# Forget-gate attention, convolution, mixture of experts, retention, Fourier mixing and FFN

A Trainium2 kernel in Tile, and a series of changes to it. Each change is traced through the code, then its result is given.

The kernel processes 512 tokens of width 1024 on one core, and carries most matmul operands as F32R high and low parts that mm3 multiplies in three matmuls. Generators for independent stages are woven together, while Feed loads weights on the SP queue and splits them ahead of use in planned order. Tiles come from tagged pools, such as 35 slots of tag B and banks of PSUM, and the framework inserts the waits between engines from tile accesses. For the experts, n2 writes normalised rows to h2d, each expert gathers up to CAP of them by sidx, turns them with the tensor engine, and multiplies gate, up and down weights. Tokens beyond CAP are handled by a fallback loop under tc.If(nmost > CAP).

## The inputs

The reference program's inputs, by name, type and shape:

~~~text
x: float32 [1, 512, 1024]
p: float32 [1, 1, 512, 256]
attn_norm_g: float32 [1, 1024]
w_in: float32 [1, 1024, 5128]
b_f: float32 [1, 8]
q_norm_g: float32 [1, 64]
k_norm_g: float32 [1, 64]
conv_w: float32 [1, 3, 512]
w_out_att: float32 [1, 512, 1024]
w_out_conv: float32 [1, 512, 1024]
w_o: float32 [1, 1024, 1024]
ffn_norm_g: float32 [1, 1024]
w_rg: float32 [1, 1024, 4]
b_rg: float32 [1, 4]
w_re: float32 [1, 1024, 16]
b_re: float32 [1, 16]
w_gate: float32 [1, 16, 1024, 256]
w_up: float32 [1, 16, 1024, 256]
w_down: float32 [1, 16, 256, 1024]
ple_norm_g: float32 [1, 1024]
w_pg: float32 [1, 1024, 1024]
w_ple: float32 [1, 256, 1024]
c_2: float32 [1, 1024]
ctx_2: float32 [1, 256, 1024]
c_ctx_2: float32 [1024]
w_mod_2: float32 [1, 1024, 6144]
b_mod_2: float32 [1, 6144]
norm1_w_2: float32 [1, 1024]
w_in_2: float32 [1, 1024, 3584]
ret_decay_f_2: float32 [1, 8]
ret_decay_b_2: float32 [1, 8]
w_ret_out_2: float32 [1, 1024, 1024]
w_four_out_2: float32 [1, 512, 1024]
w_branch_gate_2: float32 [1, 1024, 2048]
b_branch_gate_2: float32 [1, 2048]
w_out_2: float32 [1, 1024, 1024]
norm2_w_2: float32 [1, 1024]
w_up_2: float32 [1, 1024, 5632]
conv_w_2: float32 [1, 3, 5632]
conv_b_2: float32 [1, 5632]
w_down_2: float32 [1, 2816, 1024]
final_norm_w_2: float32 [1024]
~~~

## The kernel

This version passes the check below. Parts that the changes do not touch are left out, as marked.

~~~python
from collections import deque
from contextlib import nullcontext
from itertools import chain, islice
import numpy as np
import concourse.bass as bass
import concourse.tile as tile
from concourse import mybir
from concourse._compat import with_exitstack
F32 = mybir.dt.float32
F32R = mybir.dt.float32r
BF16 = mybir.dt.bfloat16
I32 = mybir.dt.int32
AF = mybir.ActivationFunctionType
ALU = mybir.AluOpType
AX = mybir.AxisListType
PSUM = bass.MemoryType.PSUM
DRAM = bass.MemoryType.DRAM
P = 128
S = 512
D = 1024
NT = S // P
KT = D // P
EPS = 1e-6
CAP = 96
MORE = -(-(S - CAP) // CAP)
NEG = -1e30
DEEP = 3
R_F = 0.7
R_ATT0 = 0.33
A_ATT0 = -1.6
R_ATT = 0.5 * 4
R_G1 = 0.1
R_RET = 1.5 / 4
R_FOUR = 0.37
R_G2 = 0.15
C_LATE = 1
# ... lines 37 to 41 left out
def constants():
# ... lines 43 to 53 left out
    pos = np.stack([i + 1, 127 - i, 255 - i, 127 - i, 128 - i, i, i, 128 + i], 1)
    inv = 10000.0 ** (-np.arange(16, dtype=np.float64) / 16)
    inv = inv.astype(f).astype(np.float64)
    t = np.arange(S, dtype=np.float64)
    ang = np.concatenate([np.floor(t / 64)[:, None] * inv, (t % 64)[:, None] * inv], 1)
    ang = ang.astype(f).astype(np.float64)
    cs = np.stack([np.cos(ang), np.sin(ang)], 0).reshape(2, NT, P, 32)
    cs = cs.transpose(2, 0, 1, 3).reshape(P, -1)
    misc = np.concatenate([eye, iota, tok.reshape(P, -1), kio, ebase, pos, cs], 1)
    rel = i[None, :] - i[:, None]
    dec = np.concatenate([np.maximum(rel, 0), np.maximum(-rel, 0),
                          (rel >= 0).astype(float), (rel <= 0).astype(float)], 1)
    w128 = 2 * np.pi * np.outer(i, i) / 128
    dft1 = np.concatenate([np.cos(w128), np.sin(w128)], 1)
    once = np.concatenate([causal, tri, dec, dft1], 1)
    n = np.arange(S // 2)
    k = np.concatenate([2 * n, 2 * n + 1])
    w512 = 2 * np.pi * (np.outer(n, k) % S) / S
    dft2 = np.concatenate([np.cos(w512), -np.sin(w512)], 0) / 256.0
    return {
        "k_misc": np.ascontiguousarray(misc, dtype=f),
        "k_once": np.ascontiguousarray(once, dtype=f),
        "k_dft2": np.ascontiguousarray(dft2, dtype=f),
    }
MISC = {}
_o = 0
for _n, _w in (("eye", P), ("iota", P), ("tok", 8), ("kio", 4), ("ebase", 16), ("pos", 8),
               ("cos", NT * 32), ("sin", NT * 32)):
    MISC[_n] = (_o, _o + _w)
    _o += _w
MISC_W = _o
def weave(main, side, ratio, drain=True, acc=0.0):
    for _ in main:
        acc += ratio
# ... lines 88 to 91 left out
    if side is not None and drain:
        yield from side
def interleave(main, side, ratio, drain=True, acc=0.0):
    for _ in weave(main, side, ratio, drain, acc):
        pass
def run(gen, side=None, ratio=0.0, acc=0.0):
    interleave(gen, side, ratio, False, acc)
class Feed:
    def __init__(self, deep):
        self.deep, self.todo, self.done, self.no = deep, deque(), deque(), 0
    def plan(self, jobs):
        n = len(jobs)
        self.todo.extend(zip(range(self.no, self.no + n), jobs))
        self.no += n
        return deque(range(self.no - n, self.no))
    def take(self, nos, n=1, deep=None):
        while self.todo and len(self.done) < max(n, deep or self.deep):
            i, job = self.todo.popleft()
            self.done.append((i, job()))
        res = [self.done.popleft() for _ in range(n)]
        assert [i for i, _ in res] == [nos.popleft() for _ in range(n)]
        return [r for _, r in res]
@with_exitstack
def fused_blocks(ctx, tc, a, out, probe=None, upto=99):
# ... lines 116 to 119 left out
    cst = ctx.enter_context(tc.tile_pool(name="cst", bufs=1))
    big = ctx.enter_context(tc.tile_pool(name="big", bufs=6))
    mid = ctx.enter_context(tc.tile_pool(name="mid", bufs=5))
    unit = ctx.enter_context(tc.tile_pool(name="unit", bufs=35))
    tiny = ctx.enter_context(tc.tile_pool(name="tiny", bufs=12))
    wraw = ctx.enter_context(tc.tile_pool(name="wraw", bufs=3))
    whl = ctx.enter_context(tc.tile_pool(name="whl", bufs=4))
    psm = ctx.enter_context(tc.tile_pool(name="psm", bufs=4, space=PSUM))
    pss = ctx.enter_context(tc.tile_pool(name="pss", bufs=2, space=PSUM))
    pst = ctx.enter_context(tc.tile_pool(name="pst", bufs=2, space=PSUM))
    drm = ctx.enter_context(tc.tile_pool(name="drm", bufs=1, space=DRAM))
    def A(name, dt=F32):
        return big.tile([P, 2048], dt, tag="A", name=name)
    def T(name, dt=F32, w=1024):
        return mid.tile([P, w], dt, tag="T", name=name)
    def B(name, dt=F32, w=512):
        return unit.tile([P, w], dt, tag="B", name=name)
    def sm(name, w, dt=F32, parts=P):
        return tiny.tile([parts, w], dt, tag="s" if w <= 16 else "l", name=name)
    def pmm(name):
        return psm.tile([P, 512], F32, tag="mm", name=name)
    def psd(name):
        return pss.tile([P, 512], F32, tag="sd", name=name)
    def ptr(name):
        return pst.tile([P, 512], F32, tag="tp", name=name)
    def v3(ap, k):
        return ap.rearrange("p (k c) -> p k c", k=k)
    def bc(ap, shape):
        return ap.to_broadcast(shape)
    def split(src, hi, lo, eng=None):
        act.copy(hi, src)
        return (eng or dve).tensor_tensor(lo, src, hi.bitcast(F32), op=ALU.subtract)
    def new_hl():
        return [whl.tile([P, 1024], F32R, tag=u, name="w" + u) for u in ("hi", "lo")]
    def wsplit(src, n):
        hi, lo = new_hl()
        if len(src.shape) == 3:
            k = src.shape[1]
            split(src, v3(hi[:, :n], k), v3(lo[:, :n], k))
        else:
            split(src, hi[:, :n], lo[:, :n])
        return hi, lo
    def mm3(ps, x, y, first, last):
        pe.matmul(ps, x[0], y[0], start=first, stop=False)
        pe.matmul(ps, x[0], y[1], start=False, stop=False)
        pe.matmul(ps, x[1], y[0], start=False, stop=last)
    def wrows(w, c0, c1):
        return lambda kt, n: w[kt * P:(kt + n) * P, c0:c1].rearrange("(k p) c -> p k c", p=P)
    def new_raw(own=True):
        return wraw.tile([P, 2048], F32, tag="raw", name="raw") if own else A("raw_a")
# ... lines 170 to 176 left out
    def tok_gemm(acts, pieces, ktn, evac, nt=NT, last=0, pre=None):
# ... lines 178 to 182 left out
        raw = [pre]
        def load(i):
            kt, n, s, m = subs[i]
            if s == 0 and (i or pre is None):
                raw[0] = tok_raw(pieces, kt, n)
            return wsplit(raw[0][:, s * 512:(s + m) * 512], m * 512)
        nos = feed.plan([lambda i=i: load(i) for i in range(len(subs))])
        def steps():
            ps = [pmm("ps_tok") for _ in range(nt)]
            def mul(t, i, w):
                kt, n, s, m = subs[i]
                for j in range(m):
                    k = kt + s + j
                    mm3(ps[t], [v[:, t * P:(t + 1) * P] for v in acts[k]],
                        [v[:, j * 512:(j + 1) * 512] for v in w], k == 0, k == ktn - 1)
            for i in range(first):
                w, = feed.take(nos)
                for t in range(nt):
                    mul(t, i, w)
                    if i == len(subs) - 1:
                        evac(t, ps[t])
                    yield 1
            if last:
                ws = feed.take(nos, last)
                for t in range(nt):
                    for i, w in enumerate(ws):
                        mul(t, first + i, w)
                    evac(t, ps[t])
                    yield 1
        return steps()
    def feat_plan(pieces):
        rv = []
        def load(m):
            if m == 0:
                rv.append(v3(new_raw(), 8))
                for k0, n, off, wd, rows in pieces:
                    sp.dma_start(rv[0][:, k0:k0 + n, off:off + wd], rows(0, n))
            return [v3(u, 8) for u in wsplit(rv[0][:, :, m * P:(m + 1) * P], 1024)]
        return feed.plan([lambda m=m: load(m) for m in range(2)])
    def feat_step(nos, acts, name):
        w, = feed.take(nos)
        ps = pmm(name)
        yield from feat_mm(ps, w, acts)
        return ps
    def feat4(w, evac, acts):
        raw = [None]
        def load(i):
            q, s = divmod(i, 2)
            if s == 0:
                raw[0] = v3(new_raw(), 4)
                sp.dma_start(raw[0], wrows(w, q * 512, q * 512 + 512)(0, 4))
            return [v3(u, 4) for u in wsplit(raw[0][:, :, s * 256:(s + 1) * 256], 1024)]
        nos = feed.plan([lambda i=i: load(i) for i in range(4)])
        def steps():
            for i in range(4):
                ws, = feed.take(nos)
                for m in range(2):
                    ps = pmm("ps_f4")
                    yield from feat_mm(ps, [u[:, :, m * P:(m + 1) * P] for u in ws], acts)
                    evac(2 * i + m, ps)
        return steps()
    def keep(dst):
        def f(m, ps):
            o = B("kept")
            act.copy(o, ps)
            dst.append(o)
        return f
    def gate_merge(wcols, bias, acts, first, second, dst):
        nos = [feat_plan([(0, KT, 0, 256, wcols(i, mp * 256, mp * 256 + 256))]) for mp in range(4) for i in range(2)]
        def steps():
            for mp in range(4):
                for i, src in enumerate((first, second)):
                    for m in range(2):
                        f = 2 * mp + m
                        ps = yield from feat_step(nos[2 * mp + i], acts, "ps_gt")
                        g = B("gate")
                        act.activation(g, ps, AF.Sigmoid, bias=0.0 if bias is None else bias(8 * i + f))
                        dve.tensor_mul(src[f], src[f], g)
                        if i:
                            dve.tensor_add(src[f], src[f], first[f])
                            h, l = B("mg_hi", F32R), B("mg_lo", F32R)
                            split(src[f], h, l)
                            dst.append((h, l))
# ... lines 266 to 272 left out
    misc = cst.tile([P, MISC_W], F32, name="misc")
    def C(name):
        return misc[:, MISC[name][0]:MISC[name][1]]
    ident = C("eye")
    xA = [A("x0"), A("x1")]
    xin = a["x"][0]
    def load_x(dst, t):
        sp.dma_start(dst[t // 2][:, (t % 2) * D:(t % 2 + 1) * D], xin[t * P:(t + 1) * P, :])
    def rows_of(x2):
        return [x2[t // 2][:, (t % 2) * D:(t % 2 + 1) * D] for t in range(NT)]
    def bcast_row(name, row):
        g = T(name)
        sp.dma_start(g, row.partition_broadcast(P))
        return g
    mhalf = cst.tile([P, 16], F32, name="mhalf")
    dve.memset(mhalf, -0.5)
    one = cst.tile([P, 1], F32, name="one")
    dve.memset(one, 1.0)
    first_ss = [[cst.tile([P, 1], F32, name=f"first_ss{i}{t}") for t in range(NT)] for i in range(2)]
# ... lines 292 to 306 left out
    def first_half(which):
        return lambda t, x, ins=None: sq_sum(x[:, :D // 2], first_ss[which][t])
    def row_rstd(x, part=None):
        if part is None:
            return rsqrt(sq_sum(x), 1)
        return rsqrt(sq_sum(x[:, D // 2:]), 1, part)
    class NormT:
        def __init__(self, gain=None, keep=None, over=None, cols=None, on_act=(), on_dve=()):
            self.gain, self.cols, self.keep, self.on_act, self.on_dve = gain, cols, keep, on_act, on_dve
            if keep is not None:
                return
            if over is not None:
                self.hi, self.lo, self.acts = over.hi, over.lo, over.acts
                return
            self.hi = [A("nt_hi", F32R) for _ in range(2)]
            self.lo = [A("nt_lo", F32R) for _ in range(2)]
            self.acts = [(v3(self.hi[k // 4], 4)[:, k % 4, :], v3(self.lo[k // 4], 4)[:, k % 4, :])
                         for k in range(KT)]
        def behind(self, t, x, part, ins, then=None):
            if t:
                with tc.issue_after(ins.ins):
                    self.turn(t - 1, self.last)
                    if then is not None:
                        then(t - 1)
            self.last = self.do(t, x, part, t < NT - 1)
            if then is not None and t == NT - 1:
                then(t)
        def do(self, t, x, part=None, later=False):
            r = row_rstd(x, part)
            xs = []
            for h in range(2):
                xn = B("xn")
                c = slice(512 * h, 512 * h + 512)
                xs.append(xn)
                if self.cols is None:
                    u, g = [w.rearrange("t (p k) -> t k p", k=KT)[:, 4 * h:4 * h + 4, :] for w in (x, self.gain)]
                    dve.scalar_tensor_tensor(v3(xn, 4), u, r, g, op0=ALU.mult, op1=ALU.mult)
                elif h in self.on_dve:
                    dve.tensor_scalar(xn, x[:, c], r, None, op0=ALU.mult)
                else:
                    act.activation(xn, x[:, c], AF.Copy, scale=r)
                if self.keep is not None:
                    sp.dma_start(self.keep[t * P:(t + 1) * P, c], xn)
            if not later:
                self.turn(t, xs)
            return xs
        def turn(self, t, xs):
            self.tile = []
            for h, xn in enumerate(xs):
                pt = ptr("pt_n")
                for j in range(4):
# ... lines 358 to 391 left out
    g_attn = cst.tile([P, KT], F32, name="g_attn")
# ... lines 393 to 402 left out
    def qk_evac(which):
        def f(t, ps):
# ... lines 405 to 409 left out
            with tc.issue_after(s.ins):
                for scale in late:
                    scale()
            r = rsqrt(ss, 8)
            late[:] = [lambda: dve.tensor_tensor(v3(n, 8), v3(n, 8), bc(r[:, :, None], [P, 8, 64]), op=ALU.mult)]
            if t == NT - 1:
                late.pop()()
            qk[which][t] = n
        late = []
        return f
    vsp = []
    def v_evac(t, ps):
        if not vsp:
            vsp.extend((A("v_hi", F32R), A("v_lo", F32R)))
        split(ps, vsp[0][:, t * 512:(t + 1) * 512], vsp[1][:, t * 512:(t + 1) * 512])
    crow = [T(n, F32R) for n in ("c_pos", "c_one", "c_neg")]
    act.copy(crow[1][:8, :], bc(one[:8, :], [8, 1024]))
    crows = drm.tile([2, 8, 4, S], F32, name="crows")
    crows_dst = [[crows[0, :, 0:2]], [crows[0, :, 2:4], crows[1, :, 0:2]], [crows[1, :, 2:4]]]
    bf = cst.tile([8, 1], F32, name="bf")
    fw = B("fw", w=64)
    fwr = B("fwr", F32R, 128)
    gemm_q = tok_gemm(hT, w_q, KT, qk_evac(0), last=3, pre=raw0)
    gemm_k = tok_gemm(hT, w_k, KT, qk_evac(1), last=3)
    gemm_v = tok_gemm(hT, w_v, KT, v_evac)
# ... lines 435 to 456 left out
    colsA = cst.tile([P, P], F32, name="colsA")
    colsB = cst.tile([P, P], F32, name="colsB")
    silu_c = cst.tile([P, 16], F32, name="silu_c")
    gq = cst.tile([P, 2], F32, name="gq")
    def columns():
        for r, c in ((rowsA, colsA), (rowsB, colsB)):
            pt = ptr("pt_c")
            pe.transpose(pt[:, :P], r, ident)
            dve.tensor_copy(c, pt[:, :P])
        dve.tensor_scalar(gq[:, 0:1], colsA[:, 120:121], 0.125, None, op0=ALU.mult)
        dve.tensor_copy(gq[:, 1:2], colsA[:, 121:122])
        yield 1
    def cw2col(j, m):
        return colsA[:, 44 * j + m:44 * j + m + 1] if j < 2 else colsB[:, m:m + 1]
    def cb2col(m):
        return colsB[:, 44 + m:45 + m]
    def cw1col(j, m):
        return colsB[:, 88 + 4 * j + m:89 + 4 * j + m]
    def bgcol(m):
        return colsA[:, 88 + m:89 + m]
    once = T("once")
    sp.dma_start(once, a["k_once"])
    rw = B("rw", w=160)
    rwv = v3(rw, KT)
    sp.dma_start(rwv[:, :, 0:4], a["w_rg"][0].rearrange("(p k) c -> p k c", p=P))
    sp.dma_start(rwv[:, :, 4:20], a["w_re"][0].rearrange("(p k) c -> p k c", p=P))
    rwr = cst.tile([P, 320], F32R, name="rwr")
    split(rwv, *[rwr.rearrange("p (k s c) -> p s k c", k=KT, s=2)[:, i] for i in range(2)])
    rb = cst.tile([P, 20], F32, name="rb")
    sp.dma_start(rb[:, 0:4], a["b_rg"][0].partition_broadcast(P))
    sp.dma_start(rb[:, 4:20], a["b_re"][0].partition_broadcast(P))
    identb = cst.tile([P, P], BF16, name="identb")
    dve.tensor_copy(identb, ident)
    maskb = cst.tile([P, P], BF16, name="maskb")
    dve.tensor_copy(maskb, once[:, 0:128])
    trib = cst.tile([P, P], BF16, name="trib")
    dve.tensor_copy(trib, once[:, 128:256])
    onesb = cst.tile([P, P], BF16, name="onesb")
    dve.memset(onesb, 1.0)
    tokb = cst.tile([P, NT, 2], BF16, name="tokb")
    dve.tensor_copy(tokb, C("tok").rearrange("p (t j) -> p t j", t=NT))
    pick = cst.tile([P, 4], F32R, name="pick")
# ... lines 499 to 503 left out
    dft1 = [cst.tile([P, 256], F32R, name="dft1_hi"), cst.tile([P, 256], F32R, name="dft1_lo")]
    split(once[:, 768:1024], dft1[0], dft1[1])
    ed = cst.tile([P, 16], F32, name="ed")
    eneg = cst.tile([P, 16], F32, name="eneg")
    dec = cst.tile([P, 8, 8], F32, name="dec")
    g128 = cst.tile([P, 8], F32, name="g128")
    dmat = drm.tile([P, D], F32, name="dmat")
# ... lines 511 to 534 left out
    md = drm.tile([8, D], F32, name="md")
    w_mod = a["w_mod_2"][0]
    def mod_row(acc, bias, norm, dst):
        parts = []
        for n in range(2):
# ... lines 540 to 552 left out
    def md_cols(name, gain, shift):
# ... lines 554 to 558 left out
        cols = cst.tile([P, 16], F32, name=name)
        dve.tensor_copy(cols, pt[:, :16])
        return cols[:, :8], cols[:, 8:]
    def halves_of(row):
        return row.rearrange("(q c) -> q c", q=2)
# ... lines 564 to 619 left out
    def before_ffn():
        for b in (2, 3, 4, 5):
            yield from mod_block(b)
# ... lines 623 to 625 left out
    def kc_evac(t, ps):
        kcx.append(B("kc"))
        act.copy(kcx[t], ps)
# ... lines 629 to 639 left out
    def vc_evac(t, ps):
        h, l = B("vc_hi", F32R), B("vc_lo", F32R)
        split(ps, h, l)
        vcx[t].append((h, l))
# ... lines 644 to 652 left out
    def ctx_gemm(c):
        return tok_gemm(hcT, [(0, 512, wrows(w_in2, c, c + 512))], KT, kc_evac if c == 512 else vc_evac, 2)
    def forget_gate():
        psf = psd("ps_f")
        for k in range(KT):
            mm3(psf[:8, :], (fwr[:, k * 8:k * 8 + 8], fwr[:, 64 + k * 8:72 + k * 8]), hT[k], k == 0, k == KT - 1)
        z = B("z")
        dve.tensor_scalar(z[:8, :], psf[:8, :], bf, None, op0=ALU.add)
        az = B("az")
        dve.scalar_tensor_tensor(az[:8, :], z[:8, :], -1.0, z[:8, :], op0=ALU.mult, op1=ALU.max)
        act.activation(az[:8, :], az[:8, :], AF.Exp, scale=-1.0)
        act.activation(az[:8, :], az[:8, :], AF.Ln, bias=one[:8, :])
        dve.scalar_tensor_tensor(z[:8, :], z[:8, :], 0.0, az[:8, :], op0=ALU.min, op1=ALU.subtract)
        csum = B("csum")
        zero8 = B("zero8")
        dve.memset(zero8[:8, :], 0.0)
        dve.tensor_tensor_scan(csum[:8, :], z[:8, :], zero8[:8, :], 0.0, op0=ALU.add, op1=ALU.add)
        split(csum[:8, :], crow[0][:8, :512], crow[0][:8, 512:])
        act.mul(crow[2][:8, :], crow[0][:8, :].bitcast(F32), -1.0)
        for u, dsts in zip(crow, crows_dst):
            for d in dsts:
                sp.dma_start(d.rearrange("h i s -> h (i s)"), u[:8, :].bitcast(F32))
        yield 1
    interleave(gemm_k, chain(forget_gate(), columns()), R_F)
    head_ops = {}
    def qk_turn(hp):
        pts = []
        for w in range(2):
            pt = ptr("pt_qk")
            for t in range(NT):
                pe.transpose(pt[:, t * P:(t + 1) * P], qk[w][t][:, hp * P:(hp + 1) * P], ident)
            pts.append(pt)
        for j in range(2):
            h = 2 * hp + j
            r = slice(64 * j, 64 * j + 64)
            o = slice(64 - 64 * j, 128 - 64 * j)
            q, k = pts[0][r, :], pts[1][r, :]
            g = [gq[r, w:w + 1] for w in range(2)]
            qs, ks, q2, k2 = (B(n, F32R) for n in ("q_hl", "k_hh", "q_hc", "k_lc"))
            act.activation(qs[r, :], q, AF.Copy, scale=g[0])
            act.activation(ks[r, :], k, AF.Copy, scale=g[1])
            dve.scalar_tensor_tensor(qs[o, :], q, g[0], qs[r, :].bitcast(F32), op0=ALU.mult, op1=ALU.subtract)
            act.activation(q2[:64, :], q, AF.Copy, scale=g[0])
            act.activation(ks[o, :], k, AF.Copy, scale=g[1])
            dve.scalar_tensor_tensor(k2[:64, :], k, g[1], ks[r, :].bitcast(F32), op0=ALU.mult, op1=ALU.subtract)
            for i, dst in enumerate((q2, k2)):
                pool.dma_start(dst[64:68, :].bitcast(F32), crows[i, h])
            head_ops[h] = qs, ks, q2, k2
    yattT = []
    probs = {}
    def scores(h, qbs=range(4)):
        qs, ks, q2, k2 = head_ops[h]
        probs.setdefault(h, [])
        for qb in qbs:
            nk = (qb + 1) * P
            ps = psd("ps_s")
            pe.matmul(ps[:, :nk], qs[:, qb * P:nk], ks[:, :nk], start=True, stop=False)
            pe.matmul(ps[:, :nk], q2[:68, qb * P:nk], k2[:68, :nk], start=False, stop=False)
            pe.matmul(ps[:, qb * P:nk], identb, maskb, start=False, stop=True)
            nm = sm("nm", 1)
            dve.tensor_reduce(nm, ps[:, :nk], axis=AX.X, op=ALU.max, negate=True)
            pr = B("pr")
            rs = sm("rs", 1)
            act.activation(pr[:, :nk], ps[:, :nk], AF.Exp, bias=nm, accum_out=rs)
            rr = sm("rr", 1)
            dve.reciprocal(rr, rs)
            dve.tensor_scalar(pr[:, :nk], pr[:, :nk], rr, None, op0=ALU.mult)
            probs[h].append(pr)
    def values(h):
        hp, j = divmod(h, 2)
        rows = slice(64 * j, 64 * j + 64)
        if j == 0:
            yattT.append((B("ya_hi", F32R), B("ya_lo", F32R)))
        yh, yl = yattT[hp]
        pn = probs.pop(h)
        src = {}
        for kbs in ((0,), (1, 3), (2,)):
            pt = ptr("pt_p")
            off = 0
            for kb in kbs:
                for qb in range(kb, 4):
                    pe.transpose(pt[:, off:off + P], pn[qb][:, kb * P:(kb + 1) * P], ident)
                    off += P
            ph, pl = B("p_hi", F32R), B("p_lo", F32R)
            split(pt[:, :off], ph[:, :off], pl[:, :off])
            off = 0
            for kb in kbs:
                w = (4 - kb) * P
                src[kb] = [u[:, off:off + w] for u in (ph, pl)]
                off += w
        yield 1
        if h < 7:
            scores(h + 1, (0, 1))
        yield 1
        ps = psd("ps_y")
        for kb in range(4):
            v = [u[:, kb * 512 + hp * P:kb * 512 + (hp + 1) * P] for u in vsp]
            mm3(ps[:, kb * P:], v, src[kb], kb == 0, kb == 3)
        split(ps[rows, :], yh[rows, :], yl[rows, :])
        yield 1
        if h < 7:
            scores(h + 1, (2, 3))
        yield 1
    def attention_start():
        for hp in range(2):
            qk_turn(hp)
            if hp == 0:
                scores(0)
            yield 1
    def attention():
        for h in range(8):
            if h in (2, 4):
                qk_turn(h // 2 + 1)
            yield from values(h)
    yconvT = []
    def conv():
        c0 = {"b": 1544, "c": 2056, "u": 2568}
        nos = {(mp, s): feat_plan([(0, KT, 0, 256, wrows(w_in, c0[s] + mp * 256, c0[s] + mp * 256 + 256))])
               for mp in range(2) for s in "cub"}
        def steps():
            for mp in range(2):
                cc, y = [], []
                for m in range(2):
                    ps = yield from feat_step(nos[mp, "c"], hT, "ps_cc")
                    cc.append(B("cc"))
                    act.copy(cc[m], ps)
                for m in range(2):
                    ps = yield from feat_step(nos[mp, "u"], hT, "ps_cu")
                    u = cc[m]
                    dve.tensor_mul(u, u, ps)
                    f = mp * 2 + m
                    yy = B("yy")
                    dve.tensor_scalar(yy, u, cw1col(2, f), None, op0=ALU.mult)
                    for jj in (1, 0):
                        d = 2 - jj
                        dve.scalar_tensor_tensor(yy[:, d:], u[:, :S - d], cw1col(jj, f), yy[:, d:],
                                                 op0=ALU.mult, op1=ALU.add)
                    y.append(yy)
                for m in range(2):
                    ps = yield from feat_step(nos[mp, "b"], hT, "ps_cb")
                    dve.tensor_mul(y[m], y[m], ps)
                    h, l = B("yc_hi", F32R), B("yc_lo", F32R)
                    split(y[m], h, l)
                    yconvT.append((h, l))
        return steps()
# ... lines 798 to 810 left out
    X = rows_of(xA)
    g_ffn = bcast_row("g_ffn", a["ffn_norm_g"][0])
    h2d = drm.tile([S, D], F32, name="h2d")
    n2 = NormT(g_ffn, keep=h2d)
    def add_evac(n, after=None):
        def f(t, ps):
            xs = X[t][:, n * 512:(n + 1) * 512]
            ins = dve.tensor_add(xs, xs, ps)
            if after is not None:
                after(t, X[t], ins)
        return f
    yd = drm.tile([16 * CAP, D], F32, name="yd")
    wg, wu, wd = a["w_gate"][0], a["w_up"][0], a["w_down"][0]
    chunk_no = [0]
    def expert_raw():
        chunk_no[0] += 1
        return new_raw((chunk_no[0] - 1) % 7 > 3)
    def w8(w):
        return w.rearrange("(p k) c -> p (k c)", k=KT)
    class Expert:
        def __init__(self, e):
            self.e, self.raw, self.parts = e, [], None
        def weights(self):
            e = self.e
            for q in range(2):
                raw = expert_raw()
                for i, w in enumerate((wg, wu)):
                    sp.dma_start(raw[:, 1024 * i:1024 * i + 1024], w8(w[e])[:, 1024 * q:1024 * q + 1024])
                self.raw.append(raw)
        def weights_early(self):
            self.parts = []
            for q in range(4):
                for w in (wg, wu):
                    self.parts.append(B("early"))
                    sp.dma_start(self.parts[-1], w8(w[self.e])[:, 512 * q:512 * q + 512])
        def split_up(self, i):
            if self.parts is None:
                return wsplit(v3(self.raw[i // 2], 2)[:, :, (i % 2) * 512:(i % 2 + 1) * 512], 1024)
            hl = new_hl()
            for j in range(2):
                split(self.parts[2 * i + j], *[u[:, 512 * j:512 * j + 512] for u in hl])
            return hl
        def weights_down(self):
            raw = expert_raw()
            sp.dma_start(v3(raw, 2), wrows(wd[self.e], 0, D)(0, 2))
            self.raw.append(raw)
        def gather(self):
            e = self.e
            self.xg = T("xg")[:CAP, :]
            pool.indirect_dma_start(out=self.xg, out_offset=None, in_=h2d[:, :],
                                    in_offset=bass.IndirectOffsetOnAxis(ap=sidx[:, e:e + 1], axis=0))
        def turn_x(self):
            xg = self.xg
            self.xs = [[B("xgT_hi", F32R), B("xgT_lo", F32R)] for _ in range(2)]
            n = 4 * CAP
            for h in range(2):
                pt = ptr("pt_x")
                for j in range(4):
                    self.turned = pe.transpose(pt[:, j * CAP:(j + 1) * CAP],
                                               xg[:, (4 * h + j) * P:(4 * h + j + 1) * P], ident[:CAP, :CAP])
                self.ready = split(pt[:, :n], *[u[:, :n] for u in self.xs[h]])
        def plan_up(self):
            self.up_nos = feed.plan([lambda i=i: self.split_up(i) for i in range(4)])
        def plan_down(self):
            self.down_nos = feed.plan([lambda i=i: wsplit(self.raw[-1][:, i * 1024:(i + 1) * 1024], 1024)
                                       for i in range(2)])
        def up(self, half=None):
            ps = pmm("ps_gu")[:CAP, :]
            for i in range(4):
                if i == 2 and half is not None:
                    half()
                w, = feed.take(self.up_nos)
                for j in range(2):
                    k = 2 * i + j
                    mm3(v3(ps, 2), [u[:, k % 4 * CAP:(k % 4 + 1) * CAP] for u in self.xs[k // 4]],
                        [v3(v, 2)[:, :, j * 256:(j + 1) * 256] for v in w], k == 0, k == KT - 1)
            hid = B("hid")[:CAP, :256]
            act.activation(hid, ps[:, :256], AF.Silu)
            dve.tensor_mul(hid, hid, ps[:, 256:])
            self.hid = hid
        def turn(self):
            pt = ptr("pt_h")
# ... lines 893 to 896 left out
        def down(self):
            e, ht = self.e, self.ht
            w = feed.take(self.down_nos, 2)
            y = T("y")[:CAP, :]
            for n in range(2):
# ... lines 902 to 919 left out
    def route(t, x, ins):
        n2.behind(t, x, first_ss[0][t], ins, logits)
# ... lines 922 to 946 left out
    ge = cst.tile([P, NT, 4], F32, name="ge")
# ... lines 948 to 957 left out
    z2 = cst.tile([P, NT], F32, name="z2")
# ... lines 959 to 975 left out
    posv = v3(posm, NT)
    def slot_tokens(e0, n, base):
        oh = T("oh", BF16, NT * n * CAP)
        ohv = oh.rearrange("p (t e s) -> p t e s", t=NT, e=n)
# ... lines 980 to 994 left out
    sidx = cst.tile([CAP, 16], I32, name="sidx")
    def slots(e0, n):
        return dve.tensor_copy(sidx[:, e0:e0 + n], slot_tokens(e0, n, 0))
    begun = slots(0, 1)
    with tc.issue_after(begun.ins):
# ... lines 1000 to 1005 left out
        mosti = cst.tile([P, 1], I32, name="mosti")
# ... lines 1007 to 1010 left out
    def ple_plan():
        raw = []
        def load(k):
            if k == 0:
                raw.append(new_raw())
                sp.dma_start(v3(raw[0], 2), wrows(a["w_ple"][0], 0, D)(0, 2))
            return wsplit(raw[0][:, k * 1024:(k + 1) * 1024], 1024)
        nos = feed.plan([lambda k=k: load(k) for k in range(2)])
        def steps():
            w = feed.take(nos, 2)
            for n in range(2):
                for t in range(NT):
                    ps = pmm("ps_ple")
                    for k in range(2):
                        mm3(ps, [v[:, t * P:(t + 1) * P] for v in pT[k]],
                            [v[:, n * 512:n * 512 + 512] for v in w[k]], k == 0, k == 1)
                    ple[t, n] = B("ple")
                    act.copy(ple[t, n], ps)
                    yield 1
# ... lines 1030 to 1052 left out
    for e in range(16):
# ... lines 1054 to 1073 left out
        if e == 7:
            with tc.issue_after(ex[7].ready.ins):
# ... lines 1076 to 1083 left out
                gates = cst.tile([P, 2, NT], F32, name="gates")
                dve.tensor_mul(gates[:, 0, :], gv, rden)
                dve.tensor_mul(gates[:, 1, :], gates[:, 0, :], z2)
                trow = cst.tile([P, 2, NT], I32, name="trow")
                frow = cst.tile([P, 2, NT], I32, name="frow")
                fgate = cst.tile([P, 2, NT], F32, name="fgate")
# ... lines 1090 to 1116 left out
    yf = drm.tile([16 * MORE * CAP, D], F32, name="yf")
    fid = drm.tile([16 * MORE, CAP], I32, name="fid")
    nmost = nc.values_load(mosti[0:1, 0:1], min_val=0, max_val=S,
                           skip_runtime_bounds_check_because="a count of tokens")
    with tc.If(nmost > CAP):
# ... lines 1122 to 1129 left out
        with tc.For_i(0, 16 * MORE, 1) as q:
            ix = sm("fx", 1, I32)[:CAP, :]
            sp.dma_start(ix, fid[bass.ds(q, 1), :].rearrange("c p -> p c"))
            xg = T("fxg")[:CAP, :]
            pool.indirect_dma_start(out=xg, out_offset=None, in_=h2d[:, :],
                                    in_offset=bass.IndirectOffsetOnAxis(ap=ix[:, 0:1], axis=0))
            xT = T("fxT", w=KT * CAP)
            for h in range(2):
                pt = ptr("pt_fx")
                for j in range(4):
                    pe.transpose(pt[:, j * CAP:(j + 1) * CAP], xg[:, (4 * h + j) * P:(4 * h + j + 1) * P],
                                 ident[:CAP, :CAP])
                dve.tensor_copy(xT[:, 4 * CAP * h:4 * CAP * (h + 1)], pt[:, :4 * CAP])
            e = q // MORE
            w = [A("fwg"), A("fwu")]
            for i, src in enumerate((a["w_gate"], a["w_up"])):
                sp.dma_start(v3(w[i], KT), src[0, bass.ds(e, 1)].rearrange("o (p k) c -> p (o k) c", p=P))
            ps = pmm("ps_fgu")
            for i in range(2):
                for k in range(KT):
                    pe.matmul(ps[:CAP, 256 * i:256 * i + 256], xT[:, k * CAP:(k + 1) * CAP],
                              w[i][:, k * 256:(k + 1) * 256], start=k == 0, stop=k == KT - 1)
            hid = B("fhid")
# ... lines 1153 to 1181 left out
    def rows_at(r0):
        return lambda w, c0, c1: lambda kt, n: w[r0 + kt * P:r0 + (kt + n) * P, c0:c1].rearrange(
            "(k p) c -> p k c", p=P)
# ... lines 1185 to 1210 left out
        def steps():
            yield from qkv_steps
            for m in range(2):
                ps = yield from feat_step(gate_nos, h4, "ps_g")
                sg.append(B("sg2"))
                act.activation(sg[m], ps, AF.Silu)
        return steps()
    found = {}
    def fetch(t, i):
        found[t, i] = T("yg")
        pool.indirect_dma_start(out=found[t, i], out_offset=None, in_=yd[:, :],
                                in_offset=bass.IndirectOffsetOnAxis(ap=trow[:, i, t:t + 1], axis=0))
    def combine(t):
        for i in range(2):
            dve.scalar_tensor_tensor(X[t], found[t, i], gates[:, i, t:t + 1], X[t], op0=ALU.mult, op1=ALU.add)
        n3.do(t, X[t])
# ... lines 1227 to 1263 left out
    def ret_core(g):
        qkv, v, sg = groups.pop(g)
        c = g * P
        def rv(i, hh):
            return qkv[:, :, i * P + hh * 64:i * P + hh * 64 + 64]
        qkT = []
# ... lines 1270 to 1283 left out
    def ret_cores():
# ... lines 1285 to 1295 left out
        for o in o_heads:
# ... lines 1297 to 1299 left out
            yield 1
    def ret_head(hd, hh, rv, qkT, v, sg, dmh):
        tq, tk = B("tq"), B("tk")
        for tt, i in ((tq, 0), (tk, 1)):
# ... lines 1304 to 1374 left out
        for n in range(NT):
            c = slice(n * P, n * P + P)
            act.activation(on[:, c], on[:, c], AF.Identity, scale=rstd[:, n:n + 1], bias=nmr[:, n:n + 1])
        yield 1
        pt = ptr("pt_o")
# ... lines 1380 to 1382 left out
        o_heads.append(sg[hh])
        yield 1
    zT = []
    def fourier():
        nos = [feat_plan([(0, KT, 0, 256, wrows(w_in2, 3072 + mp * 256, 3328 + mp * 256))]) for mp in range(2)]
        raw = []
        def load(i):
            if i == 0:
                raw.append(new_raw())
                sp.dma_start(v3(raw[0], 4), a["k_dft2"].rearrange("(k p) c -> p k c", p=P))
            return wsplit(raw[0][:, i * 1024:(i + 1) * 1024], 1024)
        dft_nos = feed.plan([lambda i=i: load(i) for i in range(2)])
        def steps():
            fT, aT, w = [], {}, []
            def project():
                f = len(fT)
                ps = yield from feat_step(nos[f // 2], h4, "ps_f2")
                h, l = B("fT_hi", F32R), B("fT_lo", F32R)
                split(ps, h, l)
                fT.append((h, l))
            def along_dims(gp):
                for t in range(2):
                    ps = [pmm("ps_d1") for _ in range(2)]
                    for u in range(2):
                        for i in range(2):
                            x = [y[:, (t + 2 * u) * P:(t + 2 * u + 1) * P] for y in fT[2 * gp + i]]
                            mm3(ps[u][:, i * 256:i * 256 + 256], x, dft1, True, True)
                        yield 1
                    half = B("half")
                    act.copy(half, ps[0])
                    for o, op in enumerate((ALU.add, ALU.subtract)):
                        d = B("fold")
                        dve.tensor_tensor(d, half, ps[1], op=op)
                        if gp:
                            h, l = B("a_hi", F32R), B("a_lo", F32R)
                        else:
                            hl = T("a_hl", F32R)
                            h, l = hl[:, :512], hl[:, 512:]
                        split(d, h, l)
                        aT[gp, t, o] = (h, l)
            def along_rows(g):
                if not w:
                    w.extend(feed.take(dft_nos, 2))
                ps = pmm("ps_d2")
                c = g % 2 * 256
                for o in range(2):
                    for i in range(2):
                        for t in range(2):
                            mm3(ps[:, o * 256:o * 256 + 256], [u[:, c + i * P:c + i * P + P] for u in aT[g // 2, t, o]],
                                [u[:, t * 512 + o * 256:t * 512 + o * 256 + 256] for u in w[i]],
                                i + t == 0, i + t == 2)
                    yield 1
                h, l = B("z_hi", F32R), B("z_lo", F32R)
                split(v3(ps, 2), *[u.rearrange("p (k o) -> p o k", o=2) for u in (h, l)])
                zT.append((h, l))
            for part in (project(), project(), project(), along_dims(0), project(), along_dims(1),
                         along_rows(0), along_rows(1), along_rows(2), along_rows(3)):
                yield from part
        return steps()
    o_ret, o_four, mergedT = [], [], []
    def ret_out():
        nos = [feat_plan([(0, KT, 0, 256, wrows(a["w_ret_out_2"][0], mp * 256, mp * 256 + 256))]) for mp in range(4)]
        def steps():
            for m in range(8):
                ps = yield from feat_step(nos[m // 2], oT, "ps_ro")
                keep(o_ret)(m, ps)
        return steps()
# ... lines 1450 to 1478 left out
    HB = 11
    def ffn_up(m, hidT, toks=(slice(0, S),)):
        nos = feat_plan([(0, KT, 0, P, wrows(w_up, m * P, m * P + P)),
                         (0, KT, P, P, wrows(w_up, 2816 + m * P, 2944 + m * P))])
        def steps():
            ps = [None, None]
            if len(toks) > 1:
                w = feed.take(nos, 2)
                ps = [pmm("ps_up") for _ in range(2)]
                for tk in toks:
                    for i in range(2):
                        yield from feat_mm(ps[i][:, tk], w[i], [[u[:, tk] for u in x] for x in h2T])
            u = []
            for i in range(2):
                f = 22 * i + m
                if len(toks) == 1:
                    ps[i] = yield from feat_step(nos, h2T, "ps_up")
                y = B("up")
                act.activation(y, ps[i], AF.Identity, scale=cw2col(1, f), bias=cb2col(f))
                dve.scalar_tensor_tensor(y[:, 1:], ps[i][:, :S - 1], cw2col(0, f), y[:, 1:], op0=ALU.mult, op1=ALU.add)
                dve.scalar_tensor_tensor(y[:, :S - 1], ps[i][:, 1:], cw2col(2, f), y[:, :S - 1],
                                         op0=ALU.mult, op1=ALU.add)
                if i == 0:
                    act.activation(y, y, AF.Gelu_apprx_tanh)
                u.append(y)
            dve.tensor_mul(u[0], u[0], u[1])
            h, l = B("hid_hi", F32R), B("hid_lo", F32R)
            split(u[0], h, l)
            hidT.append((h, l))
        return steps()
    done = []
    def finish(t, x, ins):
# ... lines 1511 to 1518 left out
        r = row_rstd(x, first_ss[1][t])
        def scale():
            for h in range(2):
                c = slice(512 * h, 512 * h + 512)
# ... lines 1523 to 1554 left out
_INS = ['x', 'p', 'attn_norm_g', 'w_in', 'b_f', 'q_norm_g', 'k_norm_g', 'conv_w', 'w_out_att',
# ... lines 1556 to 1560 left out
_OUTS = [((1, 512, 1024), 'float32')]
def kernel(**inputs):
# ... lines 1563 to 1571 left out
    for name, v in host.items():
        arrays[f"in_{name}_dram"] = v
        args[name] = nc.dram_tensor(f"in_{name}_dram", v.shape, _mybir.dt.from_np(v.dtype), kind="ExternalInput").ap()
    shape, dtype = _OUTS[0]
    out = nc.dram_tensor("out_0_dram", shape, _mybir.dt.from_np(_np.dtype(dtype)), kind="ExternalOutput").ap()
# ... lines 1577 to 1581 left out
~~~

## The check

Each version is built for the chip and then run in the instruction-level simulator with its race detector on. The run must end, and the outputs must be finite and agree with the reference within bounds. A version can fail by a data race (a PSUM bank conflict among them), a semaphore race, a deadlock, NaN or inf, wrong values, a read of memory that it has not written, or a refusal by the build. The simulator fills memory that was never written with NaN and refuses most reads of bytes that still belong to an earlier tile. Tile gives a tile its slot at its first write; tiles of one tag take their slots in the order in which the code first writes them, while other ready work may be reordered; a deadlock over slots is found when the kernel is built.

## Change 1, to the kernel above

~~~diff
--- before.py
+++ after.py
@@ -882,8 +882,8 @@
                 w, = feed.take(self.up_nos)
                 for j in range(2):
                     k = 2 * i + j
-                    mm3(v3(ps, 2), [u[:, k % 4 * CAP:(k % 4 + 1) * CAP] for u in self.xs[k // 4]],
-                        [v3(v, 2)[:, :, j * 256:(j + 1) * 256] for v in w], k == 0, k == KT - 1)
+                    mm3(ps, [u[:, k % 4 * CAP:(k % 4 + 1) * CAP] for u in self.xs[k // 4]],
+                        [v[:, j * 512:(j + 1) * 512] for v in w], k == 0, k == KT - 1)
             hid = B("hid")[:CAP, :256]
             act.activation(hid, ps[:, :256], AF.Silu)
             dve.tensor_mul(hid, hid, ps[:, 256:])
~~~

The change makes Expert.up multiply each k against columns j * 512 to (j + 1) * 512 of the split weights and write ps as one run of 512 columns, where it used strided v3 views. Two things are to be checked: whether each 512-column block that split_up returns holds the gate and up columns of one k, and whether ps[:, :256] holds only gate sums when AF.Silu reads it.

weights puts `w8(w[e])` of the gate in columns 0 to 1023 of raw and of the up weights in 1024 to 2047, four k of 256 columns each. split_up takes `v3(self.raw[i // 2], 2)[:, :, (i % 2) * 512:(i % 2 + 1) * 512]`, so hi and lo hold gate 2i, gate 2i + 1, up 2i, up 2i + 1. The branch over parts copies the gate part to columns 0 to 511 and the up part to 512 to 1023, the same layout. Block j = 0 is therefore gate columns of two k and block j = 1 up columns of two k.

For j = 0, x of k = 2i adds its product with gate 2i to ps[:, :256] and with gate 2i + 1 to ps[:, 256:]. For j = 1, x of k = 2i + 1 adds up 2i to the first half and up 2i + 1 to the second. Only k == 0 starts the sum, so all eight k accumulate this way. The shapes fit, 512 columns into 512, and nothing refuses. AF.Silu reads a mixture of gate and up products, and hid is wrong for every expert.

Verdict: it gives wrong values.

Result: the version gave wrong values.

~~~text
output 0 (1, 512, 1024): relative error 4.119e-01 (under 2e-2 is asked for); farthest at (0, 95, 9): -2.051988363265991 for 2.5523486137390137
~~~

## Change 2, to the kernel above

~~~diff
--- before.py
+++ after.py
@@ -842,13 +842,13 @@
             for q in range(4):
                 for w in (wg, wu):
                     self.parts.append(B("early"))
-                    sp.dma_start(self.parts[-1], w8(w[self.e])[:, 512 * q:512 * q + 512])
+                    sp.dma_start(v3(self.parts[-1], 2), wrows(w[self.e], 0, 256)(2 * q, 2))
         def split_up(self, i):
             if self.parts is None:
-                return wsplit(v3(self.raw[i // 2], 2)[:, :, (i % 2) * 512:(i % 2 + 1) * 512], 1024)
+                return wsplit(self.raw[i // 2][:, (i % 2) * 1024:(i % 2 + 1) * 1024], 1024)
             hl = new_hl()
             for j in range(2):
-                split(self.parts[2 * i + j], *[u[:, 512 * j:512 * j + 512] for u in hl])
+                split(v3(self.parts[2 * i + j], 2), *[v3(u, 2)[:, :, 256 * j:256 * j + 256] for u in hl])
             return hl
         def weights_down(self):
             raw = expert_raw()
~~~

The change loads weights_early's parts through wrows with rows grouped (k p), and makes split_up return contiguous raw columns or parts interleaved per k. Two things are to be checked: whether both branches of split_up lay out columns as Expert.up's v3(v, 2) slices expect, and whether the weight rows in block k are the features that turn_x puts in block k of self.xs.

weights is unchanged: raw holds gate for four k in columns 0 to 1023, then up for the same four. The new slice `self.raw[i // 2][:, (i % 2) * 1024:(i % 2 + 1) * 1024]` is thus four gate blocks for even i and four up blocks for odd i. For i = 0, j = 0, `v3(v, 2)[:, :, j * 256:(j + 1) * 256]` picks gate 0 and gate 2 for x of k = 0, so ps[:, 256:] collects gate products. In the parts branch the columns run gate 2i, up 2i, gate 2i + 1, up 2i + 1, and the same slice picks two gate blocks for j = 0 and two up blocks for j = 1. Neither branch fits Expert.up.

There is a second fault. NormT.do writes h2d column 128k + p from feature 8p + k, and turn_x puts that feature on partition p of block k. `wrows(w[self.e], 0, 256)(2 * q, 2)` puts row 128k + p there, so block 0, partition 1 pairs feature 8 with row 1. The sums mix halves already, and the expert outputs are wrong.

Verdict: it gives wrong values.

Result: the version gave wrong values.

~~~text
output 0 (1, 512, 1024): relative error 4.178e-01 (under 2e-2 is asked for); farthest at (0, 189, 986): 1.2898682355880737 for -3.7979254722595215
~~~

## Change 3, to the kernel above

~~~diff
--- before.py
+++ after.py
@@ -339,8 +339,7 @@
                 c = slice(512 * h, 512 * h + 512)
                 xs.append(xn)
                 if self.cols is None:
-                    u, g = [w.rearrange("t (p k) -> t k p", k=KT)[:, 4 * h:4 * h + 4, :] for w in (x, self.gain)]
-                    dve.scalar_tensor_tensor(v3(xn, 4), u, r, g, op0=ALU.mult, op1=ALU.mult)
+                    dve.scalar_tensor_tensor(xn, x[:, c], r, self.gain[:, c], op0=ALU.mult, op1=ALU.mult)
                 elif h in self.on_dve:
                     dve.tensor_scalar(xn, x[:, c], r, None, op0=ALU.mult)
                 else:
~~~

The change makes NormT.do, when cols is None, scale contiguous columns x[:, c] by r and self.gain[:, c], where it gathered every KT-th column. Two things are to be checked: whether the column order of h2d matches the row order in which w8 and the fallback load expert weights, and whether the tiles n2 turns for logits match the block order of rwv.

n2 has keep=h2d, and NormT.do now scales x[:, c] in place order, so column 128k + p of h2d is feature 128k + p. gather copies those rows to xg, and turn_x transposes columns 128k to 128k + 127, which puts feature 128k + p on partition p of block k. w8 is still `"(p k) c -> p (k c)"`: block k holds weight row 8p + k on partition p. The two numbers agree only for feature 0 and feature 1023. In block 0, partition 1 multiplies feature 1 by row 8. The fallback's `"o (p k) c -> p (o k) c"` loads row 8p + k as well.

The router has the same fault. rwv is filled through `rearrange("(p k) c -> p k c", p=P)`, so its block k also holds row 8p + k, while the halves of xn that turn walks in four blocks hold feature 128k + p. Routing is met first, because gather reads sidx, the slots that routing assigns. Tokens go to wrongly scored experts, whose gate and up sums then pair features with foreign weight rows. All values stay finite, and the output is wrong.

Verdict: it gives wrong values.

Result: the version gave wrong values.

~~~text
output 0 (1, 512, 1024): relative error 4.659e-01 (under 2e-2 is asked for); farthest at (0, 28, 653): 5.701760768890381 for 0.5912526845932007
~~~

## Change 4, to the kernel above

~~~diff
--- before.py
+++ after.py
@@ -339,8 +339,7 @@
                 c = slice(512 * h, 512 * h + 512)
                 xs.append(xn)
                 if self.cols is None:
-                    u, g = [w.rearrange("t (p k) -> t k p", k=KT)[:, 4 * h:4 * h + 4, :] for w in (x, self.gain)]
-                    dve.scalar_tensor_tensor(v3(xn, 4), u, r, g, op0=ALU.mult, op1=ALU.mult)
+                    dve.scalar_tensor_tensor(xn, x[:, c], r, self.gain[:, c], op0=ALU.mult, op1=ALU.mult)
                 elif h in self.on_dve:
                     dve.tensor_scalar(xn, x[:, c], r, None, op0=ALU.mult)
                 else:
@@ -478,8 +477,8 @@
     sp.dma_start(once, a["k_once"])
     rw = B("rw", w=160)
     rwv = v3(rw, KT)
-    sp.dma_start(rwv[:, :, 0:4], a["w_rg"][0].rearrange("(p k) c -> p k c", p=P))
-    sp.dma_start(rwv[:, :, 4:20], a["w_re"][0].rearrange("(p k) c -> p k c", p=P))
+    sp.dma_start(rwv[:, :, 0:4], a["w_rg"][0].rearrange("(k p) c -> p k c", p=P))
+    sp.dma_start(rwv[:, :, 4:20], a["w_re"][0].rearrange("(k p) c -> p k c", p=P))
     rwr = cst.tile([P, 320], F32R, name="rwr")
     split(rwv, *[rwr.rearrange("p (k s c) -> p s k c", k=KT, s=2)[:, i] for i in range(2)])
     rb = cst.tile([P, 20], F32, name="rb")
@@ -825,8 +824,6 @@
     def expert_raw():
         chunk_no[0] += 1
         return new_raw((chunk_no[0] - 1) % 7 > 3)
-    def w8(w):
-        return w.rearrange("(p k) c -> p (k c)", k=KT)
     class Expert:
         def __init__(self, e):
             self.e, self.raw, self.parts = e, [], None
@@ -834,21 +831,22 @@
             e = self.e
             for q in range(2):
                 raw = expert_raw()
-                for i, w in enumerate((wg, wu)):
-                    sp.dma_start(raw[:, 1024 * i:1024 * i + 1024], w8(w[e])[:, 1024 * q:1024 * q + 1024])
+                rv = v3(raw, 4)
+                sp.dma_start(rv[:, :, 0:256], wrows(wg[e], 0, 256)(4 * q, 4))
+                sp.dma_start(rv[:, :, 256:512], wrows(wu[e], 0, 256)(4 * q, 4))
                 self.raw.append(raw)
         def weights_early(self):
             self.parts = []
             for q in range(4):
                 for w in (wg, wu):
                     self.parts.append(B("early"))
-                    sp.dma_start(self.parts[-1], w8(w[self.e])[:, 512 * q:512 * q + 512])
+                    sp.dma_start(v3(self.parts[-1], 2), wrows(w[self.e], 0, 256)(2 * q, 2))
         def split_up(self, i):
             if self.parts is None:
-                return wsplit(v3(self.raw[i // 2], 2)[:, :, (i % 2) * 512:(i % 2 + 1) * 512], 1024)
+                return wsplit(self.raw[i // 2][:, (i % 2) * 1024:(i % 2 + 1) * 1024], 1024)
             hl = new_hl()
             for j in range(2):
-                split(self.parts[2 * i + j], *[u[:, 512 * j:512 * j + 512] for u in hl])
+                split(v3(self.parts[2 * i + j], 2), *[v3(u, 2)[:, :, 256 * j:256 * j + 256] for u in hl])
             return hl
         def weights_down(self):
             raw = expert_raw()
@@ -882,8 +880,8 @@
                 w, = feed.take(self.up_nos)
                 for j in range(2):
                     k = 2 * i + j
-                    mm3(v3(ps, 2), [u[:, k % 4 * CAP:(k % 4 + 1) * CAP] for u in self.xs[k // 4]],
-                        [v3(v, 2)[:, :, j * 256:(j + 1) * 256] for v in w], k == 0, k == KT - 1)
+                    mm3(ps, [u[:, k % 4 * CAP:(k % 4 + 1) * CAP] for u in self.xs[k // 4]],
+                        [v[:, j * 512:(j + 1) * 512] for v in w], k == 0, k == KT - 1)
             hid = B("hid")[:CAP, :256]
             act.activation(hid, ps[:, :256], AF.Silu)
             dve.tensor_mul(hid, hid, ps[:, 256:])
@@ -1143,7 +1141,7 @@
             e = q // MORE
             w = [A("fwg"), A("fwu")]
             for i, src in enumerate((a["w_gate"], a["w_up"])):
-                sp.dma_start(v3(w[i], KT), src[0, bass.ds(e, 1)].rearrange("o (p k) c -> p (o k) c", p=P))
+                sp.dma_start(v3(w[i], KT), src[0, bass.ds(e, 1)].rearrange("o (k p) c -> p (o k) c", p=P))
             ps = pmm("ps_fgu")
             for i in range(2):
                 for k in range(KT):
~~~

The change moves NormT.do's gain path, the router weights, the expert gate and up weights, and the fallback's weights from (p k) to (k p) feature order, with gate and up columns side by side per k. Two things are to be checked: whether every consumer of n2's output pairs block k with the same features, and whether both branches of split_up give Expert.up 512 columns per k.

NormT.do writes x[:, c] scaled, so block k of xn and of h2d holds feature 128k + p in column p. turn_x and the fallback's transposes move columns 128k to 128k + 127 of the gathered rows onto partitions. Every weight load now uses (k p): wrows in weights and weights_early, `"o (k p) c -> p (o k) c"` in the fallback, and both loads of rwv. Each puts row 128k + p on partition p of block k. The router and the experts therefore sum the same 1024 products as with 8p + k on both sides, in another order.

In weights, rv has four blocks of 512 columns, gate in 0 to 255 and up in 256 to 511, for k = 4q to 4q + 3. The slice of 1024 columns at (i % 2) * 1024 is k = 2i and 2i + 1. The parts branch writes gate (j = 0) and up (j = 1) at `256 * j` of each half of u, the same two k. `v[:, j * 512:(j + 1) * 512]` is then gate and up of k = 2i + j, so ps[:, :256] holds gate sums and ps[:, 256:] up sums.

Verdict: it passes the check.

Result: the version passed the check.

## Change 5, on top of change 4

~~~diff
--- before.py
+++ after.py
@@ -880,8 +880,8 @@
                 w, = feed.take(self.up_nos)
                 for j in range(2):
                     k = 2 * i + j
-                    mm3(ps, [u[:, k % 4 * CAP:(k % 4 + 1) * CAP] for u in self.xs[k // 4]],
-                        [v[:, j * 512:(j + 1) * 512] for v in w], k == 0, k == KT - 1)
+                    mm3(v3(ps, 2), [u[:, k % 4 * CAP:(k % 4 + 1) * CAP] for u in self.xs[k // 4]],
+                        [v3(v, 2)[:, :, j * 256:(j + 1) * 256] for v in w], k == 0, k == KT - 1)
             hid = B("hid")[:CAP, :256]
             act.activation(hid, ps[:, :256], AF.Silu)
             dve.tensor_mul(hid, hid, ps[:, 256:])
~~~

The change returns Expert.up to strided v3 views of ps and of the split weights, taking 256 columns from each half per k. Two things are to be checked: whether v3(v, 2)[:, :, j * 256:(j + 1) * 256] selects the gate and up columns of one k in split_up's layout, and whether ps[:, :256] and ps[:, 256:] receive gate and up sums respectively.

In the version it starts from, rv puts gate in columns 0 to 255 and up in 256 to 511 of each k, and split_up copies 1024 contiguous columns. hi and lo therefore run gate 2i, up 2i, gate 2i + 1, up 2i + 1. The parts branch fills the same order through `v3(u, 2)[:, :, 256 * j:256 * j + 256]`. v3(v, 2) cuts 1024 columns into halves of 512, one half per k. Columns 0 to 255 of both halves are gate 2i and gate 2i + 1; columns 256 to 511 are up 2i and up 2i + 1. The slice selects two k of one matrix, not one k of two.

mm3 multiplies both by x of the single k = 2i + j. With j = 0, ps[:, :256] gets x of 2i times gate 2i, and ps[:, 256:] gets x of 2i times gate 2i + 1. With j = 1, x of 2i + 1 adds up 2i to the first half and up 2i + 1 to the second. Over eight k, both halves mix gate and up products. AF.Silu and the following dve.tensor_mul work on these sums, so every expert's hid is wrong.

Verdict: it gives wrong values.

Result: the version gave wrong values.

~~~text
output 0 (1, 512, 1024): relative error 4.122e-01 (under 2e-2 is asked for); farthest at (0, 95, 9): -1.915157437324524 for 2.5523486137390137
~~~

## Change 6, on top of change 4

~~~diff
--- before.py
+++ after.py
@@ -339,7 +339,8 @@
                 c = slice(512 * h, 512 * h + 512)
                 xs.append(xn)
                 if self.cols is None:
-                    dve.scalar_tensor_tensor(xn, x[:, c], r, self.gain[:, c], op0=ALU.mult, op1=ALU.mult)
+                    u, g = [w.rearrange("t (p k) -> t k p", k=KT)[:, 4 * h:4 * h + 4, :] for w in (x, self.gain)]
+                    dve.scalar_tensor_tensor(v3(xn, 4), u, r, g, op0=ALU.mult, op1=ALU.mult)
                 elif h in self.on_dve:
                     dve.tensor_scalar(xn, x[:, c], r, None, op0=ALU.mult)
                 else:
~~~

The change makes NormT.do, when cols is None, gather every KT-th column of x and self.gain into xn again, where it read contiguous columns. Two things are to be checked: whether the column order this gives h2d matches the (k p) rows that weights, weights_early and the fallback load, and whether the tiles n2 turns for logits match the (k p) rows in rwv.

The rearrange `"t (p k) -> t k p"` with k=KT takes x columns 8p + k for block k, and the result goes to xn as four blocks of 128 per half. Column 128k + p of h2d is then feature 8p + k, and after gather and turn_x partition p of block k holds that feature. In the version it starts from, weights and weights_early load through wrows, `"(k p) c -> p k c"`, so partition p of block k has weight row 128k + p. The fallback's `"o (k p) c -> p (o k) c"` gives the same row. In block 0, partition 1 multiplies feature 8 by row 1; only features 0 and 1023 meet their own rows.

rwv is also loaded with `"(k p) c -> p k c"`, row 128k + p, while the xn halves that turn walks carry feature 8p + k. The router's sums pair foreign rows too. This is met first, since gather reads sidx, which routing fills. The gain is gathered in the same order as x, so the normalised values themselves are right. The pairing with weights is not, and the routed outputs are wrong.

Verdict: it gives wrong values.

Result: the version gave wrong values.

~~~text
output 0 (1, 512, 1024): relative error 4.663e-01 (under 2e-2 is asked for); farthest at (0, 396, 434): 1.1691102981567383 for -3.833747148513794
~~~

## Change 7, on top of change 4

~~~diff
--- before.py
+++ after.py
@@ -67,9 +67,12 @@
     dft1 = np.concatenate([np.cos(w128), np.sin(w128)], 1)
     once = np.concatenate([causal, tri, dec, dft1], 1)
     n = np.arange(S // 2)
-    k = np.concatenate([2 * n, 2 * n + 1])
-    w512 = 2 * np.pi * (np.outer(n, k) % S) / S
-    dft2 = np.concatenate([np.cos(w512), -np.sin(w512)], 0) / 256.0
+    s = np.concatenate([[P], np.arange(1, P)])
+    w0, w1 = (2 * np.pi * (np.outer(i, 2 * n) % S) / S for i in (i, s))
+    w2, w3 = (2 * np.pi * (np.outer(i, 2 * n + 1) % S) / S for i in (i, s))
+    even = -np.sin(w1)
+    even[0] = np.cos(w1[0])
+    dft2 = np.concatenate([np.cos(w0), even, np.cos(w2), -np.sin(w3)], 1) / 256.0
     return {
         "k_misc": np.ascontiguousarray(misc, dtype=f),
         "k_once": np.ascontiguousarray(once, dtype=f),
@@ -1384,57 +1387,56 @@
     def fourier():
         nos = [feat_plan([(0, KT, 0, 256, wrows(w_in2, 3072 + mp * 256, 3328 + mp * 256))]) for mp in range(2)]
         raw = []
-        def load(i):
-            if i == 0:
-                raw.append(new_raw())
-                sp.dma_start(v3(raw[0], 4), a["k_dft2"].rearrange("(k p) c -> p k c", p=P))
-            return wsplit(raw[0][:, i * 1024:(i + 1) * 1024], 1024)
-        dft_nos = feed.plan([lambda i=i: load(i) for i in range(2)])
+        def load():
+            raw = new_raw()
+            sp.dma_start(raw[:, :1024], a["k_dft2"])
+            return wsplit(raw[:, :1024], 1024)
+        dft_nos = feed.plan([load])
         def steps():
-            fT, aT, w = [], {}, []
+            fT, aT, w = [], [], []
             def project():
                 f = len(fT)
                 ps = yield from feat_step(nos[f // 2], h4, "ps_f2")
+                x, uv, y = B("f_rows"), B("f_half"), B("f_fold")
+                act.copy(x, ps)
+                for i, op in enumerate((ALU.add, ALU.subtract)):
+                    dve.tensor_tensor(uv[:, 256 * i:256 * i + 256], x[:, :256], x[:, 256:], op=op)
+                uv2, uv4, y4 = v3(uv, 2), v3(uv, 4), v3(y, 4)
+                for i, op in enumerate((ALU.add, ALU.subtract)):
+                    dve.tensor_tensor(y4[:, 2 * i:2 * i + 2, 1:], uv2[:, :, 1:P], uv2[:, :, 255:P:-1], op=op)
+                act.copy(y4[:, 0::3, 0], uv4[:, 0::2, 0])
+                act.copy(y4[:, 2:0:-1, 0], uv4[:, 1::2, 0])
                 h, l = B("fT_hi", F32R), B("fT_lo", F32R)
+                split(y, h, l)
+                fT.append((h, l))
+            def along_dims(g):
+                ps = pmm("ps_d1")
+                cs = [[u[:, P * i:P * i + P] for u in dft1] for i in range(2)]
+                for j, i in enumerate((0, 1, 1, 0)):
+                    c = slice(j * P, j * P + P)
+                    mm3(ps[:, c], [u[:, c] for u in fT[g]], cs[i], True, True)
+                    if j == 2:
+                        mm3(ps[:1, c], [u[:, j * P:j * P + 1] for u in fT[g]], cs[0], True, True)
+                    if j % 2:
+                        yield 1
+                h, l = B("a_hi", F32R), B("a_lo", F32R)
                 split(ps, h, l)
-                fT.append((h, l))
-            def along_dims(gp):
-                for t in range(2):
-                    ps = [pmm("ps_d1") for _ in range(2)]
-                    for u in range(2):
-                        for i in range(2):
-                            x = [y[:, (t + 2 * u) * P:(t + 2 * u + 1) * P] for y in fT[2 * gp + i]]
-                            mm3(ps[u][:, i * 256:i * 256 + 256], x, dft1, True, True)
-                        yield 1
-                    half = B("half")
-                    act.copy(half, ps[0])
-                    for o, op in enumerate((ALU.add, ALU.subtract)):
-                        d = B("fold")
-                        dve.tensor_tensor(d, half, ps[1], op=op)
-                        if gp:
-                            h, l = B("a_hi", F32R), B("a_lo", F32R)
-                        else:
-                            hl = T("a_hl", F32R)
-                            h, l = hl[:, :512], hl[:, 512:]
-                        split(d, h, l)
-                        aT[gp, t, o] = (h, l)
+                aT.append((h, l))
             def along_rows(g):
                 if not w:
-                    w.extend(feed.take(dft_nos, 2))
+                    w.extend(feed.take(dft_nos))
                 ps = pmm("ps_d2")
-                c = g % 2 * 256
                 for o in range(2):
-                    for i in range(2):
-                        for t in range(2):
-                            mm3(ps[:, o * 256:o * 256 + 256], [u[:, c + i * P:c + i * P + P] for u in aT[g // 2, t, o]],
-                                [u[:, t * 512 + o * 256:t * 512 + o * 256 + 256] for u in w[i]],
-                                i + t == 0, i + t == 2)
+                    for i, j in enumerate(((0, 2), (3, 1))[o]):
+                        c = (2 * o + i) * 256
+                        mm3(ps[:, o * 256:o * 256 + 256], [u[:, j * P:j * P + P] for u in aT[g]],
+                            [u[:, c:c + 256] for u in w[0]], i == 0, i == 1)
                     yield 1
                 h, l = B("z_hi", F32R), B("z_lo", F32R)
                 split(v3(ps, 2), *[u.rearrange("p (k o) -> p o k", o=2) for u in (h, l)])
                 zT.append((h, l))
-            for part in (project(), project(), project(), along_dims(0), project(), along_dims(1),
-                         along_rows(0), along_rows(1), along_rows(2), along_rows(3)):
+            for part in (project(), project(), along_dims(0), project(), along_dims(1), project(), along_rows(0),
+                         along_dims(2), along_rows(1), along_dims(3), along_rows(2), along_rows(3)):
                 yield from part
         return steps()
     o_ret, o_four, mergedT = [], [], []
~~~

The change folds fourier's sequence axis before the transforms, packs index 0 of each y4 block specially, and shrinks k_dft2 to one 1024-column load. Two things are to be checked: whether y4's blocks and their index 0 entries match the rows and column blocks of dft2 that along_rows pairs with them, and whether the extra mm3 into ps[:1, c] replaces that row alone.

uv holds e[s] = x[s] + x[s + 256], then o[s] = x[s] - x[s + 256]. For s = 1 to 127, y4 blocks 0 to 3 are e[s] + e[256 - s], o[s] + o[256 - s], e[s] - e[256 - s] and o[s] - o[256 - s]. The copies put e[0], o[128], e[128], o[0] at index 0. For even outputs cosine is equal and sine opposite at s and 256 - s; for odd outputs the reverse. Blocks 0 and 3 thus need cosines, 2 and 1 sines. along_rows pairs (0, 2) with cos(w0) and even, (3, 1) with cos(w2) and -sin(w3). s sets row 0 to 128: even[0] is the cosine for e[128], and -sin serves o[128].

Along dims e[128] needs a cosine, but j = 2 uses cs[1]. The mm3 into `ps[:1, c]` follows on the tensor engine, whose matmuls complete in program order, and its start overwrites row 0. The Trainium skill's page "PSUM — Partial Sum Buffer" states that first_mm clears bits, not data, and that inactive partitions of the quadrant keep their data. Rows 1 to 127 keep their sines, and block 3 writes its own columns.

Verdict: it passes the check.

Result: the version passed the check.
